# A change to a kernel

A Trainium2 kernel in raw Bass. Each change is traced through the code before it is run; then its result is given, and at the end why.

## The inputs

From the reference program:

~~~python
D_MODEL = 1024
BATCH = 1
SEQ = 512
DEPTH = 1
DEC_BATCH = 8
DEC_SEQ = 4
PAST_LEN = 256
PAGE_SIZE = 128
A_HEADS = 4
A_DQK = 128
A_DV = 256
A_CHUNK = 64
B_HEADS = 16
B_KV = 4
B_REP = B_HEADS // B_KV
B_HD = 64
CMP_BLOCK = 64
SEL_BLOCK = 64
N_SEL = 16
WINDOW = 512
SEL_QBLOCK = 64
WIN_QBLOCK = 128
P_HEADS = 8
P_NKEYS = 128
P_EXPERTS = P_NKEYS * P_NKEYS
P_DKEY = 256
P_DHALF = P_DKEY // 2
P_TOPK = 16
P_TBLOCK = 256
DN_ALPHA = (2.0 * DEPTH) ** 0.25
DN_BETA = (8.0 * DEPTH) ** -0.25
LN_EPS = 1e-5
NEG = -1e30
SPLIT_SIZES = (A_HEADS * A_DQK, A_HEADS * A_DQK, A_HEADS * A_DV, A_HEADS, A_HEADS, A_HEADS * A_DV,
               B_HEADS * B_HD, 2 * B_KV * B_HD, 2 * B_KV * B_HD, 2 * B_KV * B_HD, 3 * B_HEADS)
D_IN = sum(SPLIT_SIZES)
kernel_name = "hybrid_mlstm_nsa_peer_step"
~~~

The reference program's inputs, by name, type and shape:

~~~text
x_prompt: float32 [1, 512, 1024]
x_sample: float32 [8, 4, 1024]
cache_cmp_kv: float32 [20, 128, 2, 4, 64]
cache_slc_kv: float32 [20, 128, 2, 4, 64]
cache_win_kv: float32 [8, 256, 2, 4, 64]
state_C: float32 [8, 4, 128, 256]
state_n: float32 [8, 4, 128]
state_m: float32 [8, 4]
page_table: int32 [8, 2]
w_in: float32 [1024, 5688]
b_in: float32 [5688]
norm_a_g: float32 [1024]
nsa_pe: float32 [2, 64, 64]
nsa_w_cmp: float32 [2, 64, 64, 64]
w_br_a: float32 [1024, 1024]
w_br_b: float32 [1024, 1024]
w_merge: float32 [1024, 2048]
w_out: float32 [1024, 1024]
ln1_g: float32 [1024]
ln1_b: float32 [1024]
peer_wq: float32 [1024, 2048]
peer_keys: float32 [8, 2, 128, 128]
peer_u: float32 [16384, 1024]
peer_v: float32 [16384, 1024]
ln2_g: float32 [1024]
ln2_b: float32 [1024]
~~~

## The kernel

This version passes the check below. Parts that the changes do not touch are left out, as marked.

~~~python
import itertools
from contextlib import ExitStack
import numpy as np
import concourse.bass as bass
from concourse import mybir
ALU = mybir.AluOpType
ACT = mybir.ActivationFunctionType
AX = mybir.AxisListType
F32 = mybir.dt.float32
F32R = mybir.dt.float32r
I32 = mybir.dt.int32
U32 = mybir.dt.uint32
P = 128
D = 1024
DC = D // P
TP = 512
DB, DS = 8, 4
TS = DB * DS
T = TP + TS
# ... lines 20 to 22 left out
NT = 5
ROWS = [P] * 4 + [TS]
HALF = T // 2
# ... lines 26 to 28 left out
AH, DQK, DV = 4, 128, 256
BH, KV, REP, HD = 16, 4, 4, 64
CB = 64
# ... lines 32 to 42 left out
    def add(self, k=1):
# ... lines 44 to 56 left out
def place(nc):
    def at(name, off, shape, dt=F32):
        return nc.alloc_sbuf_tensor_at(name, shape, dt, offset=SB0 + 4 * off)
    s = Names()
    s.at = at
    s.ident = at("ident", 0, [P, P])
# ... lines 63 to 69 stand in the diff
    s.bq_new = at("bq_new", 5632, [P, BH // 2, T])
    s.bqT = at("bqT", 1280, [P, BH // 2, T])
    s.kslT = at("kslT", 14336, [P, KV, T])
# ... lines 73 to 81 left out
    s.kT = at("kT", 27904, [P, AH, T])
    s.kn = at("kn", 30080, [P, NT, AH * DQK])
# ... lines 84 to 89 stand in the diff
    return s
TILES = ([("k", i) for i in range(4)] + [("ig", 0)] + [("v", 0), ("v", 1)] + [("bq", i) for i in range(8)]
         + [("cmp", i) for i in range(4)] + [("slc", 0), ("slc", 1), ("win", 0), ("win", 1), ("sv", 0)]
         + [("o", i) for i in range(8)] + [("q", i) for i in range(4)])
FIRST_COL = {"q": 0, "k": 512, "v": 1024, "ig": -1, "o": 2056, "bq": 3080, "cmp": 4104, "slc": 4616, "win": 5128, "sv": -1}
# ... lines 95 to 98 left out
GC = 2
NGR = DC // GC
WARM = 22
def stage_project(nc, s, io):
    at = s.at
    w0 = s.free
    w_raw = at("w_raw", w0, [P, 3, DC * P])
    w_lo = at("w_lo", w0, [P, 3, DC * P], F32R)
    w_hi = at("w_hi", w0 + 3072, [P, 2, DC * P], F32R)
    stage = at("stage", w0 + 5120, [P, 2, T])
    rbias = at("row_bias", w0 + 6208, [P, 3, 512])
    cbias = at("col_bias", w0 + 7744, [P, 40])
# ... lines 111 to 116 stand in the diff
        group_at.append(ng)
        unit_at.append(nu)
# ... lines 119 to 128 left out
    dve_units = [u - act_units[u] for u in range(nu + 1)]
    group_tile = [k for k, (name, i) in enumerate(TILES) for _ in range(NGR if name in ROW_BLOCKS else 1)]
    row_no = {("v", 0): 0, ("v", 1): 1, ("sv", 0): 2}
    cmp0, ig_tile, k_last = TILES.index(("cmp", 0)), TILES.index(("ig", 0)), TILES.index(("k", 3))
    sem = Semaphores(nc)
    with ExitStack() as ctx:
# ... lines 135 to 137 left out
        xh_done, xl_done, wh_done, wl_done, load_used = (sem("pj_xh"), sem("pj_xl"), sem("pj_wh"), sem("pj_wl"),
                                                         sem("pj_used"))
        proj_psum, dve_done, act_done = sem("proj_psum"), sem("proj_dve"), sem("proj_act")
        turn_psum, turn_done = sem("turn_psum"), sem("turn_done")
        stage_out = [sem("stage_out0"), sem("stage_out1")]
# ... lines 143 to 148 stand in the diff
        def wait_used(eng, g):
            k = group_tile[g]
            name, q = TILES[k][0], g - group_at[k]
            if name not in ROW_BLOCKS:
                eng.wait_ge(proj_psum, unit_at[k] + 2)
            elif q == NGR - 1:
                eng.wait_ge(proj_psum, unit_at[k] + NT)
            else:
                eng.wait_ge(load_used, (NGR - 1) * row_no[TILES[k]] + q + 1)
# ... lines 158 to 178 left out
        def _(pe):
            def free(u):
# ... lines 181 to 184 left out
                else:
                    pe.wait_ge(dve_done, dve_units[u - 5])
            def tile(k):
# ... lines 188 to 192 left out
                for dc in range(DC):
                    if k == 0:
                        pe.wait_ge(xl_done, dc + 1)
                    for half in range(2):
                        t0, nt = TSPLIT[half]
                        out, toks = gm[0:n, (u + half) % 6, 0:nt], slice(t0, t0 + nt)
                        hi, lo = w_hi[:, g % 2, dc * P:dc * P + n], w_lo[:, g % 3, dc * P:dc * P + n]
                        pe.matmul(out, hi, s.xTh[:, dc, toks], start=(dc == 0), stop=False)
                        pe.matmul(out, hi, s.xTl[:, dc, toks], start=False, stop=False)
                        last = pe.matmul(out, lo, s.xTh[:, dc, toks], start=False, stop=(dc == DC - 1))
                        if dc == DC - 1:
                            last.then_inc(proj_psum, 1)
            def rows_block(k):
                for q in range(NGR):
# ... lines 207 to 222 stand in the diff
                            last.then_inc(load_used, 1)
            def turn_gates():
                pe.wait_ge(ident_ready, 1)
                pe.wait_ge(dve_done, dve_units[unit_at[ig_tile] + 2])
                for t in range(NT):
                    r = ROWS[t]
# ... lines 229 to 243 stand in the diff
                pe.transpose(tr[:, 0, 0:P], s.ident[:, :], s.ident[:, :])
            for k, (name, i) in enumerate(TILES):
# ... lines 246 to 254 left out
        def _(dve):
            dve.memset(s.vn[:, :, :, DV:DV + 1], 1.0).then_inc(ones_set, 1)
            def low(g):
                dve.wait_ge(wh_done, g + 1)
                dve.tensor_tensor(w_lo[:, g % 3, :], w_raw[:, g % 3, :], w_hi[:, g % 2, :].bitcast(F32),
                                  ALU.subtract).then_inc(wl_done, 1)
            low(0)
            for dc in range(DC):
                dve.wait_ge(xh_done, dc + 1)
                dve.tensor_tensor(s.xTl[:, dc, :], x_raw[:, dc, :], s.xTh[:, dc, :].bitcast(F32), ALU.subtract)\
                   .then_inc(xl_done, 1)
            scale = {"q": 1.0, "k": DQK ** -0.5, "bq": -HD ** -0.5}
            kdup = 0
            for k, (name, i) in enumerate(TILES):
                g1 = group_at[k] + (NGR if name in ROW_BLOCKS else 1)
# ... lines 270 to 282 stand in the diff
                            dve.tensor_tensor(s.vn[0:rows, t, 2 * i:2 * i + 2, 0:DV],
                                              src.rearrange("p (h d) -> p h d", h=2),
                                              add.rearrange("p (h d) -> p h d", h=2), ALU.add).then_inc(dve_done, 1)
                        else:
                            dve.tensor_tensor(s.vsl[0:rows, t, :], src[:, 0:256], add[:, 0:256], ALU.add)
                            dve.tensor_tensor(s.vwi[0:rows, t, :], src[:, 256:512], add[:, 256:512], ALU.add)\
                               .then_inc(dve_done, 1)
                    continue
                bcol = cbias[:, tile_at[k]:tile_at[k] + 1]
                for half in range(2):
                    t0, nt = TSPLIT[half]
                    toks = slice(t0, t0 + nt)
# ... lines 295 to 299 left out
                    dve.wait_ge(proj_psum, u + half + 1)
                    if name == "ig":
                        dve.tensor_scalar(s.irow[:, toks], src[0:AH, :], bcol[0:AH, :], None, ALU.add)
                        dve.tensor_scalar(s.frow[:, toks], src[32:32 + AH, :], bcol[32:32 + AH, :], None, ALU.add)
                        dve.tensor_scalar(gatT[:, toks], src[GATE_ROW:NIG, :], bcol[GATE_ROW:NIG, :], None, ALU.add)\
                           .then_inc(dve_done, 1)
                    elif name in ("slc", "win"):
                        keys = s.kslT if name == "slc" else s.kwiT
# ... lines 308 to 322 left out
                if name in ("slc", "win"):
                    dve.wait_ge(dve_done, dve_units[u + 2])
                    keys = s.kslT if name == "slc" else s.kwiT
                    dve.tensor_copy(keys[HD:P, 2 * i, :], keys[0:HD, 2 * i, :])
                    dve.tensor_copy(keys[0:HD, 2 * i + 1, :], keys[HD:P, 2 * i + 1, :]).then_inc(keys_done, 1)
        @block.scalar
        def _(act):
# ... lines 330 to 334 left out
            def turned_gates():
                act.wait_ge(turn_psum, 1)
# ... lines 337 to 345 stand in the diff
                act.copy(s.xTh[:, dc, :], x_raw[:, dc, :]).then_inc(xh_done, 1)
            for k, (name, i) in enumerate(TILES):
# ... lines 348 to 353 left out
                if name in ACT_TILES:
# ... lines 355 to 360 left out
                    for half in range(2):
                        t0, nt = TSPLIT[half]
                        act.wait_ge(proj_psum, u + half + 1)
# ... lines 364 to 374 left out
        def _(pool):
            step = Count()
            def link(ins):
                ins.then_inc(const_step, 1)
                pool.wait_ge(const_step, step.add())
            pool.memset(s.ones[:, :], 1.0)
            link(pool.memset(s.ident[:, :], 0.0))
            pool.affine_select(out=s.ident[:, :], in_=s.ident[:, :], compare_op=ALU.not_equal, fill=1.0, base=0,
                               pattern=[[-1, P]], channel_multiplier=1).then_inc(ident_ready, 1)
            link(pool.affine_select(out=s.upper[:, :], in_=s.ones[:, :], compare_op=ALU.is_ge, fill=0.0, base=0,
                                    pattern=[[1, P]], channel_multiplier=-1))
            pr = s.pairs[:, :].rearrange("s (b t) -> s b t", b=DB)
            link(pool.affine_select(out=pr, in_=s.ones[0:TS, 0:TS].rearrange("s (b t) -> s b t", b=DB),
                                    compare_op=ALU.is_ge, fill=0.0, base=0,
# ... lines 389 to 401 stand in the diff
                    for c in range(2):
                        pool.dma_start(io.s_win_kT[c * P:(c + 1) * P, :, 0:PAST - DS],
                                       io.cache_win_kT[c * P:(c + 1) * P, :, DS:PAST]).then_inc(win_copy, 16)
                    pool.dma_start(io.s_win_v[:, 0:PAST - DS, :],
                                   io.cache_win_kv[:, DS:PAST, 1].rearrange("b t g d -> b t (g d)")).then_inc(win_copy, 16)
                if name == "cmp":
                    pool.wait_ge(act_done, act_units[unit_at[k] + 2])
                    pool.dma_start(io.cmp_T[i * P:(i + 1) * P, 0:T], stage[:, i % 2, :]).then_inc(stage_out[i % 2], 16)
                elif (name, i) in (("slc", 1), ("win", 1)):
                    keys, out = (s.kslT, io.slc_kT) if name == "slc" else (s.kwiT, io.win_kT)
                    pool.wait_ge(keys_done, 2 if name == "slc" else 4)
                    pool.dma_start(out.rearrange("(g d) t -> d g t", g=KV), keys[0:HD, :, :]).then_inc(rows_out, 16)
                    if name == "win":
                        for g in range(KV):
                            pool.dma_start(io.s_win_kT[g * HD:(g + 1) * HD, :, PAST - DS:PAST],
                                           keys[0:HD, g, TP:T].rearrange("d (b t) -> d b t", b=DB)).then_inc(rows_out, 16)
                elif name == "sv":
                    pool.wait_ge(dve_done, dve_units[unit_at[k] + NT])
# ... lines 420 to 422 left out
                    pool.dma_start(io.s_win_v[:, PAST - DS:PAST, :], s.vwi[0:TS, 4, :]).then_inc(rows_out, 16)
# ... lines 424 to 442 left out
    at = s.at
# ... lines 444 to 447 left out
def stage_mlstm(nc, s, io):
    place_compress(s)
    at, r4 = s.at, s.free
    c0 = at("c0", r4, [P, 2, DB, DV + 1])
    ew = at("ew", r4 + 4128, [P, 1280])
# ... lines 453 to 460 stand in the diff
    mrow, brow = at("mrow", r4 + 8416, [AH, T]), at("brow", r4 + 8960, [AH, T])
    lfrow, arow = at("lfrow", r4 + 4128, [AH, T]), at("arow", r4 + 4672, [AH, T])
    keep, lift = at("keep_mask", r4 + 6080, [AH, T]), at("lift_mask", r4 + 7392, [AH, T])
    small = [r4 + 9504]
    def tiny(name, shape):
        off, size = small[0], int(np.prod(shape[1:]))
        small[0] += -(-size // 8) * 8
        return at(name, off, shape)
# ... lines 469 to 475 stand in the diff
    pn = tiny("pn", [P, AH])
    mv = tiny("mv", [P, AH, NT, 2])
    st6 = tiny("st6", [P, NT, 6])
    den = tiny("den", [P, AH, NT])
    rec = tiny("rec", [P, AH, NT])
# ... lines 481 to 492 stand in the diff
    GT = 2 * DC
# ... lines 494 to 501 stand in the diff
    sem = Semaphores(nc)
    with ExitStack() as ctx:
        f_abs, f_log, masks, lf_ready, m_ready, cols_psum, cols_read, an_ready, wt_ready = (
            sem("f_abs"), sem("f_log"), sem("seg_masks"), sem("lf_ready"), sem("m_ready"), sem("cols_psum"),
            sem("cols_read"), sem("an_ready"), sem("wt_ready"))
        m_bcast, dist_ready, weight_ready, scores, p_ready = (sem("m_bcast"), sem("dist_ready"), sem("weight_ready"),
                                                              sem("ml_scores"), sem("p_ready"))
        prep_ready, kws_done, kw_ready, c0_ready, c_psum, pc_ready, pn_done = (
            sem("prep_ready"), sem("kws_done"), sem("kw_ready"), sem("c0_ready"), sem("c_psum"), sem("pc_ready"),
            sem("pn_done"))
        out_psum, out_act, out_dve, upd_psum, upd_used, c_new = (sem("out_psum"), sem("out_act"), sem("out_dve"),
                                                                 sem("upd_psum"), sem("upd_used"), sem("c_new"))
        chain, var_ready, sqrt_done, scale_ready, norm_dve, norm_act = (sem("ml_chain"), sem("var_ready"), sem("sqrt_done"),
# ... lines 515 to 520 stand in the diff
        gwh_done, gwl_done, g_psum, g_evac, bq_in = (sem("gw_high"), sem("gw_low"), sem("gate_psum"), sem("gate_evac"),
                                                     sem("bq_in"))
        g_sent = [sem("g_sent0"), sem("g_sent1")]
# ... lines 524 to 529 stand in the diff
        def _(sp):
            def load_c(h):
                if h >= 2:
                    sp.wait_ge(c_sent[h % 2], 16)
                sp.dma_start(c0[:, h % 2, :, 0:DV], io.state_C[:, h].rearrange("b p v -> p b v")).then_inc(c_in[h % 2], 16)
# ... lines 535 to 540 left out
            sp.dma_start(s.cmp_table[:, :], io.page_table.rearrange("b n -> (b n)").unsqueeze(0)).then_inc(table_in, 16)
# ... lines 542 to 567 left out
        def _(pool):
            def low(n):
                pool.wait_ge(gwh_done, n - 1)
                pool.tensor_tensor(gw_lo[:, n % 3, :, :], gw_raw[:, n % 3, :, :], gw_hi[:, n % 2, :, :].bitcast(F32),
# ... lines 572 to 586 stand in the diff
            pool.memset(keep[:, TP:T:DS], 0.0)
# ... lines 588 to 593 stand in the diff
            pool.dma_start(io.p_m.rearrange("a h -> h a"), brow[:, TP - 1:TP], allow_slow_non_contiguous=True).then_inc(small_out, 16)
            pool.dma_start(io.s_m.rearrange("b h -> h b"),
                           brow[:, TP:T].rearrange("h (b t) -> h b t", b=DB)[:, :, DS - 1],
# ... lines 597 to 600 left out
            for h in range(AH):
                for n in done_tiles((h, "c")):
                    if n + 2 < GT:
# ... lines 604 to 610 stand in the diff
                pool.wait_ge(c_new, h + 1)
                pool.dma_start(io.s_C[:, h].rearrange("b p v -> p b v"), c0[:, h % 2, :, 0:DV]).then_inc(c_sent[h % 2], 16)
# ... lines 613 to 623 left out
        def _(pe):
            def fill(key):
                for step in range(*fill_at[key]):
                    u, dc = step // 8, step % 8
                    n, half = u // 2, u % 2
                    t0, nt = TSPLIT[half]
                    out, toks = ps[:, 1, 0:nt], slice(t0, t0 + nt)
                    if dc == 0:
                        if n >= 2:
                            pe.wait_ge(gwl_done, n - 1)
                        if u:
                            pe.wait_ge(g_evac, u)
                    pe.matmul(out, gw_hi[:, n % 2, dc, :], s.xTh[:, dc, toks], start=(dc == 0), stop=False)
                    pe.matmul(out, gw_hi[:, n % 2, dc, :], s.xTl[:, dc, toks], start=False, stop=False)
                    last = pe.matmul(out, gw_lo[:, n % 3, dc, :], s.xTh[:, dc, toks], start=False, stop=(dc == DC - 1))
                    if dc == DC - 1:
                        last.then_inc(g_psum, 1)
            def slot(k):
                if k >= 2:
# ... lines 643 to 645 left out
                    else:
                        pe.wait_ge(out_dve, 2 * h + 1 + x // 5)
                return ps[:, 6 + k % 2, :]
            fill("scan")
            pe.wait_ge(m_ready, 1)
# ... lines 651 to 659 stand in the diff
            pe.wait_ge(n0_in, 16)
            pe.transpose(ps[:, 5, TS:2 * TS], n0[:, :], s.ident[0:TS, 0:TS]).then_inc(cols_psum, 1)
            fill("cols")
            pe.wait_ge(cols_read, 1)
            pe.wait_ge(an_ready, 2)
            for h in range(AH):
                if h:
                    pe.wait_ge(upd_used, DB * h)
# ... lines 668 to 681 left out
                for i in range(4):
                    last = pe.matmul(ps[:, 5, 0:DV + 1], kw[:, i, :], s.vn[:, i, h, :], start=(i == 0), stop=(i == 3))
                last.then_inc(c_psum, 1)
                pe.wait_ge(prep_ready, h + 1)
# ... lines 686 to 693 stand in the diff
                    if k == 0:
                        pe.wait_ge(p_ready, h + 1)
                    out = slot(6 * h + 1 + k)
                    for i in range(j + 1):
                        last = pe.matmul(out[:, 0:DV + 1], ew[:, offs[i] + (j - i) * P:offs[i] + (j - i + 1) * P],
                                         s.vn[:, i, h, :], start=(i == 0), stop=(i == j))
# ... lines 700 to 715 stand in the diff
            pe.wait_ge(upd_used, DB * AH)
            pe.transpose(ps[0:TS, 5, 0:DQK], nout[:, :, :].rearrange("p b h -> p (b h)"), s.ident[:, :])
            pe.transpose(ps[0:AH, 4, 0:DQK], pn[:, :], s.ident[:, :]).then_inc(n_turned, 1)
# ... lines 719 to 735 left out
        def _(dve):
            step = Count()
            def link(ins):
                ins.then_inc(chain, 1)
                dve.wait_ge(chain, step.add())
# ... lines 741 to 746 left out
            link(dve.tensor_tensor(arow[:, :], s.irow[:, :], brow[:, :], ALU.subtract))
            link(dve.tensor_tensor_scan(mrow[:, :], lift[:, :], arow[:, :], 0.0, ALU.add, ALU.max))
            dve.wait_ge(m0_in, 16)
            ms = mrow[:, TP:T].rearrange("h (b t) -> h b t", b=DB)
            m0b = m0[:, :].unsqueeze(2).broadcast_to([AH, DB, DS])
# ... lines 752 to 765 stand in the diff
                dve.wait_ge(m_bcast, h + 1)
                if h:
                    dve.wait_ge(out_psum, 6 * h)
                for i in range(4):
                    dve.tensor_scalar(ew[:, offs[i]:offs[i] + widths[i]], ps[:, 0, i * P:TP], an[:, i, h:h + 1], 0.0,
                                      ALU.subtract, ALU.max).then_inc(dist_ready, 1)
# ... lines 772 to 776 left out
                dve.tensor_tensor(kw[:, :, :], s.kn[:, 0:4, h * DQK:(h + 1) * DQK],
                                  wt[:, :, h:h + 1].broadcast_to([P, 4, DQK]), ALU.mult).then_inc(kw_ready, 1)
                dve.wait_ge(c_in[h % 2], 16 * (h // 2 + 1))
                dve.tensor_copy(c0[:, h % 2, :, DV:DV + 1], n0T[:, :, h:h + 1]).then_inc(c0_ready, 1)
# ... lines 781 to 783 left out
                link(dve.tensor_tensor(ews[:, :], ews[:, :], s.pairs[:, :], ALU.mult))
                dve.wait_ge(scores, h + 1)
                for i in range(4):
                    bank, o = score_at[i]
                    dst = ew[:, offs[i]:offs[i] + widths[i]]
# ... lines 789 to 795 stand in the diff
                link(last)
# ... lines 797 to 810 stand in the diff
            dve.wait_ge(s.pe_in, 16)
            dve.tensor_copy(s.cmpX[:, :, :, KV * 8], s.cmp_pe[:, :, :])
            dve.wait_ge(out_act, 4 * AH)
            parts = [(P, slice(0, 4)), (TS, slice(4, 5))]
# ... lines 815 to 858 left out
        def _(act):
# ... lines 860 to 873 left out
            act.activation(lfrow[:, :], lfrow[:, :], ACT.Exp, scale=-1.0).then_inc(f_log, 1)
            act.wait_ge(f_log, 1)
            act.activation(lfrow[:, :], lfrow[:, :], ACT.Ln, bias=1.0).then_inc(f_log, 1)
            gates("scan")
# ... lines 878 to 884 stand in the diff
            gates("cols")
            for h in range(AH):
                for i in range(5):
                    act.wait_ge(dist_ready, 5 * h + i + 1)
                    x = ew[:, offs[i]:offs[i] + widths[i]] if i < 4 else ews[:, :]
                    act.activation(x, x, ACT.Exp, scale=-1.0).then_inc(weight_ready, 1)
                gates((h, "c"))
                act.wait_ge(c_psum, h + 1)
                act.copy(s.kn[:, 0:4, h * DQK:h * DQK + 64], ps[:, 5, 0:DV].rearrange("p (a b) -> p a b", a=4))\
                   .then_inc(pc_ready, 1)
                act.copy(pn[:, h:h + 1], ps[:, 5, DV:DV + 1]).then_inc(pn_done, 1)
                for k, j in enumerate((3, 2, 1, 0)):
# ... lines 897 to 903 stand in the diff
            act.activation(rstd[0:TS, :, 4], rstd[0:TS, :, 4], ACT.Sqrt).then_inc(sqrt_done, 1)
            act.wait_ge(scale_ready, 1)
            for j in range(NT):
                r = ROWS[j]
# ... lines 908 to 913 left out
    at = s.at
# ... lines 915 to 934 left out
def stage_compress(nc, s, io):
    place_attention(s)
    at, a0 = s.at, s.att + 2560
# ... lines 938 to 951 left out
    sem = Semaphores(nc)
    with ExitStack() as ctx:
# ... lines 954 to 957 left out
        ps = ctx.enter_context(nc.psum_tensor("ps_c", [P, 8, 512], F32))
# ... lines 959 to 966 left out
        def _(pool):
            pool.affine_select(out=s.hm[:, :], in_=s.ones[:, 0:BH], compare_op=ALU.is_ge, fill=0.0, base=0,
                               pattern=[[-8, BH]], channel_multiplier=1).then_inc(masks, 1)
            pool.wait_ge(masks, 1)
            pool.affine_select(out=s.hm[:, :], in_=s.hm[:, :], compare_op=ALU.is_ge, fill=0.0, base=7,
                               pattern=[[8, BH]], channel_multiplier=-1)
# ... lines 973 to 989 left out
            pool.affine_select(out=s.dist[:, :], in_=s.dist[:, :], compare_op=ALU.is_ge, fill=BIG, base=384,
                               pattern=[[-1, TP]], channel_multiplier=1).then_inc(dist_made, 1)
            pool.affine_select(out=s.valid[:, :, :], in_=s.ones[:, 0:32].rearrange("p (i n) -> p i n", i=4),
                               compare_op=ALU.is_ge, fill=0.0, base=1 - CB, pattern=[[P, 4], [-CB, 8]],
                               channel_multiplier=1)
            pool.affine_select(out=s.cdist[:, :, :], in_=s.cdist[:, :, :], compare_op=ALU.is_ge, fill=BIG, base=1 - CB,
                               pattern=[[P, 4], [-CB, 8]], channel_multiplier=1)
# ... lines 997 to 1023 left out
        def _(dve):
            step = Count()
            def link(ins):
                ins.then_inc(chain, 1)
                dve.wait_ge(chain, step.add())
# ... lines 1029 to 1065 left out
            keys = s.kcB[:, 16:16 + KV * 32].rearrange("p (g x) -> p g x", x=32)
# ... lines 1067 to 1095 left out
    at = s.at
# ... lines 1097 to 1110 left out
def stage_attend(nc, s, io):
    place_merge(s)
    at, a0 = s.at, s.att
# ... lines 1114 to 1144 left out
    sem = Semaphores(nc)
    with ExitStack() as ctx:
# ... lines 1147 to 1157 left out
        ps = ctx.enter_context(nc.psum_tensor("ps_a", [P, 8, 512], F32))
# ... lines 1159 to 1183 left out
        def _(pool):
# ... lines 1185 to 1191 left out
            pool.affine_select(out=sel[:, :, :, :], in_=sel[:, :, :, :], compare_op=ALU.is_equal, fill=0.0, base=0,
                               pattern=[[-8, 4], [0, BH], [-1, 8]], channel_multiplier=1).then_inc(sel_ready, 1)
# ... lines 1194 to 1320 left out
        def _(dve):
            step = Count()
            def link(ins):
                ins.then_inc(chain, 1)
                dve.wait_ge(chain, step.add())
# ... lines 1326 to 1330 left out
            def flat(x):
# ... lines 1332 to 1514 left out
def stage_merge(nc, s, io):
    at = s.at
# ... lines 1517 to 1520 left out
    sem = Semaphores(nc)
    with ExitStack() as ctx:
# ... lines 1523 to 1526 left out
        ps = ctx.enter_context(nc.psum_tensor("ps_g", [P, 8, 512], F32))
# ... lines 1528 to 1544 left out
        def _(pe):
            def product(u, m):
                q, half = u // 2, u % 2
                toks = slice(half * HALF, (half + 1) * HALF)
# ... lines 1549 to 1591 left out
        def _(dve):
# ... lines 1593 to 1600 left out
            for u in range(2 * DC):
                ec, half = u // 2, u % 2
                toks = slice(half * HALF, (half + 1) * HALF)
# ... lines 1604 to 1641 left out
    at = s.at
# ... lines 1643 to 1656 left out
    sem = Semaphores(nc)
# ... lines 1658 to 1664 left out
        ps = ctx.enter_context(nc.psum_tensor("ps_n", [P, 8, 512], F32))
# ... lines 1666 to 1769 left out
            def link(ins):
                ins.then_inc(chain, 1)
                dve.wait_ge(chain, step.add())
# ... lines 1773 to 1861 left out
        last = dve.max(out=t[:, 0:8], in_=v)
    link(last)
    for v, t, i in zip(values, tops, idxs):
        last = dve.max_index(out=i[:, 0:8], in_max=t[:, 0:8], in_values=v)
# ... lines 1866 to 1868 left out
        last = dve.match_replace(out=v, in_to_replace=t[:, 0:8], in_values=v, imm_value=-3.4e38)
    link(last)
    for v, t in zip(values, tops):
        last = dve.max(out=t[:, 8:16], in_=v)
    link(last)
    for v, t, i in zip(values, tops, idxs):
        last = dve.max_index(out=i[:, 8:16], in_max=t[:, 8:16], in_values=v)
# ... lines 1876 to 1883 left out
def stage_peer(nc, s, io):
    at = s.at
# ... lines 1886 to 1941 left out
    fold = at("fold", 52880, [P, TS])
# ... lines 1943 to 1987 left out
    sem = Semaphores(nc)
# ... lines 1989 to 2015 left out
        ps = ctx.enter_context(nc.psum_tensor("ps_e", [P, 8, 512], F32))
# ... lines 2017 to 2430 left out
            def link(ins):
                ins.then_inc(chain, 1)
                dve.wait_ge(chain, step.add())
# ... lines 2434 to 2807 left out
    tiles, cols, rows = [], [], []
# ... lines 2809 to 2855 left out
    cmp = out["cmp_T"].T.reshape(T, 2, KV, HD)
# ... lines 2857 to 2859 left out
    rows = [a[0:TP].reshape(1, TP, 2, KV, HD) for a in (cmp, slc, win)]
# ... lines 2861 to 2863 left out
~~~

## The check

Each version is built for the chip and then run in the instruction-level simulator with its race detector on. The run must end, and the outputs must be finite and agree with the reference within bounds. A version can fail by a data race, a semaphore race, a deadlock, NaN or inf, wrong values, a read of memory that it has not written, or a refusal by the build. The simulator fills memory that was never written with NaN and refuses most reads of bytes that still belong to an earlier tile.

## Change 1, to the kernel above

~~~diff
--- before.py
+++ after.py
@@ -63,7 +63,7 @@
     s.ones = at("ones", 128, [P, P])
     s.upper = at("upper", 256, [P, P])
     s.pairs = at("pairs", 384, [TS, TS])
-    s.member = at("member", 416, [TS, DB])
+    s.inside = at("inside", 416, [P, 4, 2])
     s.head_row = at("head_row", 424, [AH, AH, P])
     s.xTh = at("xT_hi", 1280, [P, DC, T], F32R)
     s.xTl = at("xT_lo", 9984, [P, DC, T], F32R)
@@ -84,6 +84,7 @@
     s.vn = at("vn", 32640, [P, NT, AH, DV + 1])
     s.oT = at("oT", 37848, [P, DC, T])
     s.yaT = at("yaT", 5632, [P, DC, T])
+    s.fold = at("sample_fold", 42320, [P, TS])
     s.free = 42968
     s.irow = at("irow", s.free + 8416, [AH, T])
     s.frow = at("frow", s.free + 8960, [AH, T])
@@ -111,6 +112,8 @@
     gcol = at("gcol", w0 + 7784, [P, DC])
     x_raw = at("x_raw", 9984, [P, DC, T])
     gatT = at("gatT", w0 + 7792, [48, T])
+    xs_hi, xs_lo = at("xs_hi", 5632, [P, DC, P], F32R), at("xs_lo", 6656, [P, DC, P], F32R)
+    kT4 = at("kT4", 42448, [P, AH, P])
     group_at, unit_at, tile_at, turn_at = [], [], [], {}
     ng = nu = nt = 0
     for name, i in TILES:
@@ -143,6 +146,7 @@
         stage_read, keys_done, gcol_in, o_scaled = sem("stage_read"), sem("keys_done"), sem("gcol_in"), sem("o_scaled")
         ones_set, win_copy, rows_out = sem("ones_set"), sem("win_copy"), sem("rows_out")
         const_step, ident_ready = sem("const_step"), sem("ident_ready")
+        xs_ready, k4_ready = sem("xs_ready"), sem("k4_ready")
         gm = ctx.enter_context(nc.psum_tensor("ps_proj", [P, 6, 512], F32))
         tr = ctx.enter_context(nc.psum_tensor("ps_turn", [P, 2, 512], F32))
         block = ctx.enter_context(nc.Block())
@@ -207,16 +211,24 @@
                     g = group_at[k] + q
                     pe.wait_ge(wl_done, g + 1)
                     for t in range(NT):
-                        rows, u = ROWS[t], unit_at[k] + t
+                        u = unit_at[k] + t
                         if q == 0:
                             free(u)
+                            if t == 4:
+                                pe.wait_ge(xs_ready, 2)
                         for c in range(GC):
-                            toks = slice(t * P, t * P + rows)
-                            out, dc = gm[0:rows, u % 6, :], GC * q + c
+                            dc, r = GC * q + c, P
                             hi, lo = w_hi[:, g % 2, c * 512:(c + 1) * 512], w_lo[:, g % 3, c * 512:(c + 1) * 512]
-                            pe.matmul(out, s.xTh[:, dc, toks], hi, start=(dc == 0), stop=False)
-                            pe.matmul(out, s.xTh[:, dc, toks], lo, start=False, stop=False)
-                            last = pe.matmul(out, s.xTl[:, dc, toks], hi, start=False, stop=(dc == DC - 1))
+                            if t < 4:
+                                xh, xl = s.xTh[:, dc, t * P:t * P + P], s.xTl[:, dc, t * P:t * P + P]
+                            elif TILES[k][0] == "v":
+                                xh, xl = xs_hi[:, dc, :], xs_lo[:, dc, :]
+                            else:
+                                xh, xl, r = s.xTh[:, dc, TP:T], s.xTl[:, dc, TP:T], TS
+                            out = gm[0:r, u % 6, :]
+                            pe.matmul(out, xh, hi, start=(dc == 0), stop=False)
+                            pe.matmul(out, xh, lo, start=False, stop=False)
+                            last = pe.matmul(out, xl, hi, start=False, stop=(dc == DC - 1))
                         if q == NGR - 1:
                             last.then_inc(proj_psum, 1)
                         elif t == NT - 1:
@@ -229,15 +241,17 @@
                     last = pe.transpose(tr[0:r, 1, t * 48:(t + 1) * 48], gatT[:, t * P:t * P + r], s.ident[0:48, 0:48])
                 last.then_inc(turn_psum, 1)
             def turn_keys(t):
-                r = ROWS[t]
                 if t == 0:
                     pe.wait_ge(dve_done, dve_units[unit_at[k_last] + 2])
                 elif t == 1:
                     pe.wait_ge(turn_done, 1)
                 else:
                     pe.wait_ge(turn_done, t)
+                if t == 4:
+                    pe.wait_ge(k4_ready, 1)
                 for h in range(AH):
-                    last = pe.transpose(tr[0:r, t % 2, h * P:(h + 1) * P], s.kT[:, h, t * P:t * P + r], s.ident[:, :])
+                    keys = s.kT[:, h, t * P:t * P + P] if t < 4 else kT4[:, h, :]
+                    last = pe.transpose(tr[:, t % 2, h * P:(h + 1) * P], keys, s.ident[:, :])
                 last.then_inc(turn_psum, 1)
             pe.wait_ge(ident_ready, 1)
             for _ in range(WARM):
@@ -270,13 +284,16 @@
                 for g in range(group_at[k] + 1, min(g1 + 1, NGROUPS)):
                     low(g)
                 u = unit_at[k]
+                if name == "cmp" and i == 1:
+                    dve.tensor_copy(kT4[:, :, :].rearrange("p h (r t) -> p h r t", r=4),
+                                    s.kT[:, :, TP:T].unsqueeze(2).broadcast_to([P, AH, 4, TS])).then_inc(k4_ready, 1)
                 if k == 0:
                     dve.wait_ge(b_in, 16)
                 if name == "v" or name == "sv":
                     b = row_no[name, i]
                     dve.wait_ge(r_in, 48)
                     for t in range(NT):
-                        rows = ROWS[t]
+                        rows = P if name == "v" else ROWS[t]
                         dve.wait_ge(proj_psum, u + t + 1)
                         src, add = gm[0:rows, (u + t) % 6, :], rbias[0:rows, b, :]
                         if name == "v":
@@ -337,9 +354,8 @@
                 act.copy(s.gat[:, 0:4, :], tr[:, 1, 0:192].rearrange("p (t n) -> p t n", t=4))
                 act.copy(s.gat[0:TS, 4, :], tr[0:TS, 1, 192:240]).then_inc(turn_done, 1)
             def turned_keys(t):
-                r = ROWS[t]
                 act.wait_ge(turn_psum, t + 2)
-                act.copy(s.kn[0:r, t, :], tr[0:r, t % 2, :]).then_inc(turn_done, 1)
+                act.copy(s.kn[:, t, :], tr[:, t % 2, :]).then_inc(turn_done, 1)
             high(0)
             for dc in range(DC):
                 act.wait_ge(x_in[dc], 16)
@@ -389,13 +405,18 @@
                                     pattern=[[-DS, DB], [0, DS]], channel_multiplier=1))
             link(pool.affine_select(out=pr, in_=pr, compare_op=ALU.is_ge, fill=0.0, base=0,
                                     pattern=[[DS, DB], [1, DS]], channel_multiplier=-1))
-            link(pool.affine_select(out=s.member[:, :], in_=s.ones[0:TS, 0:DB], compare_op=ALU.is_ge, fill=0.0,
-                                    base=0, pattern=[[-DS, DB]], channel_multiplier=1))
-            link(pool.affine_select(out=s.member[:, :], in_=s.member[:, :], compare_op=ALU.is_ge, fill=0.0,
-                                    base=DS - 1, pattern=[[DS, DB]], channel_multiplier=-1))
+            pool.wait_ge(ident_ready, 1)
+            link(pool.tensor_tensor(s.fold[:, :], s.ident[:, 0:TS], s.ident[:, TS:2 * TS], ALU.add))
+            link(pool.tensor_tensor(s.fold[:, :], s.fold[:, :], s.ident[:, 2 * TS:3 * TS], ALU.add))
+            link(pool.tensor_tensor(s.fold[:, :], s.fold[:, :], s.ident[:, 3 * TS:P], ALU.add))
             for h in range(AH):
                 link(pool.affine_select(out=s.head_row[:, h, :], in_=s.ones[0:AH, :], compare_op=ALU.is_equal,
                                         fill=0.0, base=-h, pattern=[[0, P]], channel_multiplier=1))
+            pool.wait_ge(dve_done, dve_units[unit_at[2]])
+            pool.wait_ge(xl_done, DC)
+            for out, x in ((xs_hi, s.xTh), (xs_lo, s.xTl)):
+                pool.tensor_copy(out[:, :, :].rearrange("p c (r t) -> p c r t", r=4),
+                                 x[:, :, TP:T].unsqueeze(2).broadcast_to([P, DC, 4, TS])).then_inc(xs_ready, 1)
             for k, (name, i) in enumerate(TILES):
                 if (name, i) == ("bq", 0):
                     pool.wait_ge(dve_done, dve_units[unit_at[k] + 2])
@@ -453,8 +474,9 @@
     offs, widths = [0, 512, 896, 1152], [512, 384, 256, 128]
     ews = at("ews", r4 + 5408, [TS, TS])
     kw = at("kw", r4 + 5440, [P, 4, DQK])
-    kws = at("kws", r4 + 5952, [TS, DQK])
-    kwb = at("kwb", r4 + 6080, [TS, DB, DQK])
+    kws = at("kws", r4 + 5952, [P, DQK])
+    kwb = at("kwb", r4 + 6080, [P, 2, DQK])
+    rows4 = at("rows4", r4 + 6624, [AH, 3, P])
     qb = at("qb", r4 + 7104, [P, DB * 36])
     hn4 = at("hn4", r4 + 7392, [TS, AH * DV])
     hn = at("hn", 25728, [P, 4, AH * DV])
@@ -469,7 +491,7 @@
     an = tiny("an", [P, NT, AH])
     en = tiny("en", [P, NT, AH])
     wt = tiny("wt", [P, 4, AH])
-    wsi = tiny("wsi", [TS, 2, AH])
+    wsi = tiny("wsi", [P, 2, AH])
     ab = tiny("ab", [P, AH, DB])
     n0T = tiny("n0T", [P, DB, AH])
     nout = tiny("nout", [P, DB, AH])
@@ -481,12 +503,11 @@
     rstd = tiny("rstd", [P, AH, NT])
     nbias = tiny("nbias", [P, AH, NT])
     m0 = tiny("m0", [AH, DB])
-    srow = tiny("srow", [AH, 2, TS])
     abr = tiny("abr", [AH, DB])
-    wsl = tiny("wsl", [TS, AH])
+    wsl = tiny("wsl", [P, AH])
     n0 = at("n0", 1000, [DB * AH, DQK])
     nrow = at("nrow", 1128, [DB * AH, DQK])
-    nds = at("nds", r4 + 9976, [TS, DV + 1])
+    nds = at("nds", r4 + 9976, [P, DV + 1])
     pnrow = at("pnrow", r4 + 4128, [AH, DQK])
     gw_raw, gw_lo, gw_hi = s.gw_raw, s.gw_lo, s.gw_hi
     gst = at("gate_stage", 8704, [P, 2, T])
@@ -494,8 +515,7 @@
     fill_at, filled = {}, 0
     for key, steps in ([("scan", 24), ("cols", 8)] +
                        [((h, k), n) for h in range(AH)
-                        for k, n in (("c", 16), ("e3", 8), ("e2", 4), ("e1", 4), ("e0", 4), ("g", 4), ("u1", 3), ("u2", 3),
-                                     ("u3", 2), ("end", 8))]):
+                        for k, n in (("c", 16), ("e3", 8), ("e2", 4), ("e1", 4), ("e0", 4), ("g", 4), ("u", 8), ("end", 8))]):
         fill_at[key] = (filled, filled + steps)
         filled += steps
     assert filled == 16 * GT
@@ -515,6 +535,7 @@
                                                                         sem("scale_ready"), sem("norm_dve"), sem("norm_act"))
         n_turned, n_copied, y_psum, y_done = sem("n_turned"), sem("n_copied"), sem("y_psum"), sem("y_done")
         table_in = sem("cmp_table_in")
+        marks = sem("sample_marks")
         m0_in, n0_in, small_out, c_out = sem("m0_in"), sem("n0_in"), sem("small_out"), sem("c_out")
         c_in, c_sent = [sem("c_in0"), sem("c_in1")], [sem("c_sent0"), sem("c_sent1")]
         gw_in = s.gw_in
@@ -524,6 +545,7 @@
         ps = ctx.enter_context(nc.psum_tensor("ps_m", [P, 8, 512], F32))
         block = ctx.enter_context(nc.Block())
         score_at = [(2, 0), (3, 0), (4, 0), (4, 256)]
+        update_bank = [0, 5, 2, 3]
         def done_tiles(key):
             return range(fill_at[key][0] // 16, fill_at[key][1] // 16)
         @block.sync
@@ -572,15 +594,15 @@
                                    ALU.subtract).then_inc(gwl_done, 1)
             def prepare(h):
                 if h:
-                    pool.wait_ge(upd_psum, DB * h)
+                    pool.wait_ge(upd_psum, 2 * h)
                     pool.wait_ge(out_psum, 6 * (h - 1) + 1)
-                pool.tensor_scalar(kws[:, :], s.kn[0:TS, 4, h * DQK:(h + 1) * DQK], wsi[:, 0, h:h + 1], None, ALU.mult)\
+                pool.tensor_scalar(kws[:, :], s.kn[:, 4, h * DQK:(h + 1) * DQK], wsi[:, 0, h:h + 1], None, ALU.mult)\
                     .then_inc(kws_done, 1)
                 pool.tensor_copy(qb[:, :].rearrange("p (b x) -> p b x", b=DB)[:, :, 0:DS],
                                  s.qT[:, h, TP:T].rearrange("p (b t) -> p b t", b=DB))
                 pool.wait_ge(kws_done, h + 2)
-                pool.tensor_tensor(kwb[:, :, :], kws[:, :].unsqueeze(1).broadcast_to([TS, DB, DQK]),
-                                   s.member[:, :].unsqueeze(2).broadcast_to([TS, DB, DQK]), ALU.mult).then_inc(prep_ready, 1)
+                pool.tensor_tensor(kwb[:, :, :], kws[:, :].unsqueeze(1).broadcast_to([P, 2, DQK]),
+                                   s.inside[:, 0, :].unsqueeze(2).broadcast_to([P, 2, DQK]), ALU.mult).then_inc(prep_ready, 1)
             pool.memset(keep[:, :], 1.0).then_inc(masks, 1)
             pool.memset(lift[:, :], 0.0).then_inc(masks, 1)
             pool.wait_ge(masks, 2)
@@ -588,6 +610,18 @@
             pool.memset(lift[:, TP:T:DS], -BIG).then_inc(masks, 1)
             pool.memset(qb[:, :], 0.0).then_inc(kws_done, 1)
             pool.wait_ge(kws_done, 1)
+            flat = s.inside[:, :, :].rearrange("p r i -> p (r i)")
+            pool.affine_select(out=s.inside[:, :, :], in_=s.ones[:, 0:8].rearrange("p (r i) -> p r i", r=4),
+                               compare_op=ALU.is_ge, fill=0.0, base=0, pattern=[[-36, 4], [-16, 2]],
+                               channel_multiplier=1).then_inc(marks, 1)
+            pool.wait_ge(marks, 1)
+            pool.affine_select(out=s.inside[:, :, :], in_=s.inside[:, :, :], compare_op=ALU.is_ge, fill=0.0, base=DS - 1,
+                               pattern=[[36, 4], [16, 2]], channel_multiplier=-1).then_inc(marks, 1)
+            pool.wait_ge(marks, 2)
+            pool.tensor_tensor(flat[:, 0:4], flat[:, 0:4], flat[:, 4:8], ALU.add).then_inc(marks, 1)
+            pool.wait_ge(marks, 3)
+            pool.tensor_tensor(flat[:, 0:2], flat[:, 0:2], flat[:, 2:4], ALU.add).then_inc(marks, 1)
+            pool.wait_ge(marks, 4)
             for n in done_tiles("scan"):
                 low(n + 2)
             pool.wait_ge(cols_read, 1)
@@ -604,7 +638,7 @@
                         low(n + 2)
                 pool.wait_ge(pc_ready, h + 1)
                 pool.dma_start(io.p_C[0, h].rearrange("p (a b) -> p a b", a=4), s.kn[:, 0:4, h * DQK:h * DQK + 64]).then_inc(c_out, 16)
-                for k in ("e3", "e2", "e1", "e0", "g", "u1", "u2", "u3", "end"):
+                for k in ("e3", "e2", "e1", "e0", "g", "u", "end"):
                     for n in done_tiles((h, k)):
                         if n + 2 < GT:
                             low(n + 2)
@@ -651,9 +685,10 @@
             for j in range(NT):
                 r = ROWS[j]
                 pe.transpose(ps[0:r, 4, 4 * j:4 * j + 4], brow[:, j * P:j * P + r], s.ident[0:AH, 0:AH])
-                pe.transpose(ps[0:r, 4, 32 + 4 * j:36 + 4 * j], arow[:, j * P:j * P + r], s.ident[0:AH, 0:AH])
+                pe.transpose(ps[:, 4, 32 + 4 * j:36 + 4 * j], arow[:, j * P:j * P + P] if j < 4 else rows4[:, 0, :],
+                             s.ident[0:AH, 0:AH])
             for i in range(2):
-                pe.transpose(ps[0:TS, 4, 20 + 4 * i:24 + 4 * i], srow[:, i, :], s.ident[0:AH, 0:AH])
+                pe.transpose(ps[:, 4, 20 + 4 * i:24 + 4 * i], rows4[:, 1 + i, :], s.ident[0:AH, 0:AH])
             for h in range(AH):
                 pe.matmul(ps[:, 5, h * DB:(h + 1) * DB], s.head_row[:, h, :], abr[:, :], start=True, stop=True)
                 pe.matmul(ps[:, 5, 64 + h:65 + h], s.head_row[:, h, :], mrow[:, TP - 1:TP], start=True, stop=True)
@@ -686,8 +721,9 @@
                 pe.wait_ge(c0_ready, h + 1)
                 out = slot(6 * h)
                 for b in range(DB):
-                    last = pe.matmul(out[0:TS, 0:DV + 1], qb[:, b * TS:(b + 1) * TS], c0[:, h % 2, b, :],
-                                     start=(b == 0), stop=(b == DB - 1))
+                    r = TS * (b % 4)
+                    last = pe.matmul(out[r:r + TS, 0:DV + 1], qb[:, b * TS:(b + 1) * TS], c0[:, h % 2, b, :],
+                                     start=(b < 4), stop=(b >= 4))
                 last.then_inc(out_psum, 1)
                 for k, j in enumerate((3, 2, 1, 0)):
                     fill((h, f"e{j}"))
@@ -700,16 +736,20 @@
                     last.then_inc(out_psum, 1)
                 fill((h, "g"))
                 out = slot(6 * h + 5)
-                pe.matmul(out[0:TS, 0:DV + 1], ews[:, :], s.vn[0:TS, 4, h, :], start=True, stop=True).then_inc(out_psum, 1)
+                pe.matmul(out[0:TS, 0:DV + 1], ews[:, :], s.vn[0:TS, 4, h, :], start=True, stop=False)
+                pe.wait_ge(out_dve, 2 * h + 1)
+                pe.matmul(out[0:TS, 0:DV + 1], s.fold[:, :], nds[:, :], start=False, stop=True).then_inc(out_psum, 1)
                 pe.wait_ge(pc_ready, h + 1)
                 pe.wait_ge(pn_done, h + 1)
-                for b in range(DB):
-                    if b >= 2:
-                        pe.wait_ge(upd_used, DB * h + b - 1)
-                    pe.matmul(ps[:, 5 * (1 - b % 2), 0:DV + 1], kwb[:, b, :], s.vn[0:TS, 4, h, :], start=True, stop=True)\
-                      .then_inc(upd_psum, 1)
-                    if b in (1, 3, 5):
-                        fill((h, f"u{b // 2 + 1}"))
+                for i in range(2):
+                    if i:
+                        pe.wait_ge(upd_used, DB * h + 4)
+                    for g in range(4):
+                        r = slice(TS * g, TS * g + TS)
+                        last = pe.matmul(ps[:, update_bank[g], 0:DV + 1], kwb[r, i, :], s.vn[r, 4, h, :], start=True, stop=True)
+                    last.then_inc(upd_psum, 1)
+                    if i == 0:
+                        fill((h, "u"))
                 fill((h, "end"))
             pe.wait_ge(c_new, AH)
             pe.wait_ge(pn_done, AH)
@@ -752,14 +792,16 @@
             link(dve.tensor_tensor(ms, ms, m0b, ALU.max))
             dve.tensor_tensor(brow[:, :], brow[:, :], mrow[:, :], ALU.add)
             mtb = ms[:, :, DS - 1:DS].broadcast_to([AH, DB, DS])
-            dve.tensor_copy(srow[:, 0, :].rearrange("h (b t) -> h b t", b=DB), mtb)
-            dve.tensor_tensor(srow[:, 1, :].rearrange("h (b t) -> h b t", b=DB), m0b, ms, ALU.subtract)
+            dve.tensor_copy(rows4[:, 0, :].rearrange("h (r t) -> h r t", r=4), arow[:, TP:T].unsqueeze(1).broadcast_to([AH, 4, TS]))
+            for g in range(4):
+                r = slice(TS * g, TS * g + TS)
+                dve.tensor_copy(rows4[:, 1, r].rearrange("h (b t) -> h b t", b=DB), mtb)
+                dve.tensor_tensor(rows4[:, 2, r].rearrange("h (b t) -> h b t", b=DB), m0b, ms, ALU.subtract)
             dve.tensor_tensor(abr[:, :], m0[:, :], ms[:, :, DS - 1], ALU.subtract).then_inc(m_ready, 1)
             dve.wait_ge(cols_psum, 1)
-            dve.tensor_copy(an[:, 0:4, :], ps[:, 4, 32:48].rearrange("p (j h) -> p j h", j=4))
-            link(dve.tensor_copy(an[0:TS, 4, :], ps[0:TS, 4, 48:52]))
+            link(dve.tensor_copy(an[:, :, :], ps[:, 4, 32:52].rearrange("p (j h) -> p j h", j=NT)))
             dve.tensor_tensor(wt[:, :, :], an[:, 0:4, :], ps[:, 5, 64:68].unsqueeze(1).broadcast_to([P, 4, AH]), ALU.subtract)
-            dve.tensor_tensor(wsl[:, :], an[0:TS, 4, :], ps[0:TS, 4, 20:24], ALU.subtract).then_inc(an_ready, 1)
+            dve.tensor_tensor(wsl[:, :], an[:, 4, :], ps[:, 4, 20:24], ALU.subtract).then_inc(an_ready, 1)
             dve.tensor_copy(n0T[:, :, :].rearrange("p b h -> p (b h)"), ps[:, 5, TS:2 * TS]).then_inc(an_ready, 1)
             dve.wait_ge(an_ready, 2)
             for h in range(AH):
@@ -789,7 +831,7 @@
                     dve.tensor_tensor(dst, ps[:, bank, o:o + widths[i]], dst, ALU.mult)
                 dve.tensor_tensor(ews[:, :], ps[0:TS, 4, 384:384 + TS], ews[:, :], ALU.mult).then_inc(p_ready, 1)
                 dve.wait_ge(out_psum, 6 * h + 1)
-                dve.tensor_scalar(nds[:, :], ps[0:TS, 6, 0:DV + 1], wsi[:, 1, h:h + 1], None, ALU.mult).then_inc(out_dve, 1)
+                dve.tensor_scalar(nds[:, :], ps[:, 6, 0:DV + 1], wsi[:, 1, h:h + 1], None, ALU.mult).then_inc(out_dve, 1)
                 for k, j in enumerate((3, 2, 1, 0)):
                     dve.wait_ge(out_act, 4 * h + k + 1)
                     last = dve.bn_stats(st6[:, j, :], s.vn[:, j, h, 0:DV])
@@ -797,14 +839,14 @@
                 for j in range(4):
                     dve.bn_aggr(mv[:, h, j, :], st6[:, j, :])
                 for b in range(DB):
-                    dve.wait_ge(upd_psum, DB * h + b + 1)
+                    dve.wait_ge(upd_psum, 2 * h + b // 4 + 1)
                     dve.scalar_tensor_tensor(out=c0[:, h % 2, b, :], in0=c0[:, h % 2, b, :], scalar=ab[:, h, b:b + 1],
-                                             in1=ps[:, 5 * (1 - b % 2), 0:DV + 1], op0=ALU.mult, op1=ALU.add)\
+                                             in1=ps[:, update_bank[b % 4], 0:DV + 1], op0=ALU.mult, op1=ALU.add)\
                        .then_inc(upd_used, 1)
                 dve.wait_ge(upd_used, DB * (h + 1))
                 dve.tensor_copy(nout[:, :, h:h + 1], c0[:, h % 2, :, DV:DV + 1]).then_inc(c_new, 1)
                 dve.wait_ge(out_psum, 6 * h + 6)
-                dve.tensor_tensor(s.vn[0:TS, 4, h, :], ps[0:TS, 7, 0:DV + 1], nds[:, :], ALU.add).then_inc(out_dve, 1)
+                dve.tensor_copy(s.vn[0:TS, 4, h, :], ps[0:TS, 7, 0:DV + 1]).then_inc(out_dve, 1)
                 dve.wait_ge(out_dve, 2 * h + 2)
                 link(dve.bn_stats(st6[0:TS, 4, :], s.vn[0:TS, 4, h, 0:DV]))
                 dve.bn_aggr(mv[0:TS, h, 4, :], st6[0:TS, 4, :])
@@ -878,7 +920,7 @@
             act.wait_ge(an_ready, 2)
             act.activation(en[:, 0:4, :], ps[:, 4, 0:16].rearrange("p (j h) -> p j h", j=4), ACT.Exp, scale=-1.0)
             act.activation(en[0:TS, 4, :], ps[0:TS, 4, 16:20], ACT.Exp, scale=-1.0)
-            act.activation(wsi[:, 1, :], ps[0:TS, 4, 24:28], ACT.Exp)
+            act.activation(wsi[:, 1, :], ps[:, 4, 24:28], ACT.Exp)
             act.activation(ab[:, :, :], ps[:, 5, 0:TS].rearrange("p (h b) -> p h b", h=AH), ACT.Exp)
             act.activation(wsi[:, 0, :], wsl[:, :], ACT.Exp).then_inc(cols_read, 1)
             act.activation(wt[:, :, :], wt[:, :, :], ACT.Exp).then_inc(wt_ready, 1)
@@ -897,7 +939,7 @@
                     gates((h, f"e{j}"))
                     act.wait_ge(out_psum, 6 * h + 2 + k)
                     act.copy(s.vn[:, j, h, :], ps[:, 6 + (k + 1) % 2, 0:DV + 1]).then_inc(out_act, 1)
-                for k in ("g", "u1", "u2", "u3", "end"):
+                for k in ("g", "u", "end"):
                     gates((h, k))
             act.wait_ge(var_ready, 2)
             act.activation(rstd[:, :, 0:4], rstd[:, :, 0:4], ACT.Sqrt)
~~~

### Trace

1. The hunks, in order.
 - Place: `member` becomes `inside` [P,4,2] at 416; `fold` [P,32] at 42320.
 - Project tiles: `xs_hi`/`xs_lo` [P,8,128] at 5632/6656; `kT4` [P,4,128] at 42448.
 - Semaphores `xs_ready`, `k4_ready`.
 - `rows_block`: for v at t=4, stationary from `xs_*`, 128 rows; new wait.
 - `turn_keys(4)` reads `kT4`; DVE writes `kT4` at cmp 1; v bias over 128 rows; `turned_keys` copies 128 rows.
 - Pool: `fold` built, `xs_*` copied.
 - mLSTM tiles: `kws`, `kwb` [P,2,128], `rows4` r4+6624, `wsi`, `wsl`, `nds` on 128 partitions; `srow` gone.
 - `fill_at`: u1..u3 become u. `marks`, `update_bank`.
 - Pool `prepare`, `inside` built. PE transposes, strip outputs, fold matmul, updates in banks 0,5,2,3. DVE and ACT follow.

2. Space. `inside` takes 416..424; `pairs` ends at 384+32=416 and `head_row` starts at 424. `oT` ends at 37848+4352=42200; `fold` is 42320..42352 and `kT4` 42448..42960, below `s.free` 42968. Any hidden name in 42200..42968 stands in lines left out. `rows4` is 6624..7008, inside the old `kwb` span (6080..7104). `keep_mask` ends at 6624, `qb` starts at 7104. `kwb` now ends at 6336. It still overlays `keep`, but `prepare` comes after the scan that reads `keep`, since its `wsi` follows `cols_read`. The tiny area shrinks, so `nds` at 9976 stays clear.

3. Who writes `xs_hi`, and does `bq_new`, also at 5632, destroy it? Pool waits `xl_done` 8; DVE waited `xh_done` before each low part, so both sources are complete. Copies are [P,8,4,32] with step 0 in r: column 32r+t holds token TP+t. PE waits `xs_ready` 2 at t=4. `bq` tile 0 is written only after `proj_psum` of a unit issued after v 1, and the Trainium skill's PSUM page says matmuls start and complete in program order. The overwrite is ordered.

4. Can the Pool wait close a cycle? `dve_units[unit_at[2]]` is the count after units 0..3, tiles k0 and k1. PE meets `xs_ready` first at v 0, after k0..k3 and ig, so k0 and k1 need nothing from the Pool copies. The wait on `ident_ready` before `fold` follows Pool's own increment. `fold[p,t]` is the sum of four identity strips, 1 where p mod 32 = t. No cycle.

5. `kT4`: DVE copies the `kT` tail at the top of cmp 1. Is the same-engine read of `kT` ordered? PE unit u waits `dve_done` for u-5, and DVE waits `proj_psum` of v and bq units after that, so k3's units (6 and 7) are complete. Where `turn_keys(4)` falls is in left-out lines. If it stood before cmp 0 ended, `low` at cmp 1 could starve it. The six turns use two banks in sequence, and `cmp0` is the printed anchor; nothing printed puts turn 4 that early. The transpose writes 128 rows by 128 columns per head, and `kn[:, 4, :]` is written whole.

6. v rows: `gm[0:128]`, `rbias[0:128]` and `vn[0:128, 4]` are all written; the ones column is set on all partitions. sv keeps 32 rows. The result is four copies of the decode rows in `vn` and `kn`.

7. `inside`: first select keeps p ≥ 36r+16i, second keeps p ≤ 36r+16i+3. For r=0: 0, 16; r=1: 36, 52; r=3: 108..111, 124..127. Flat index is 2r+i; adding 4:8 into 0:4, then 2:4 into 0:2, leaves the sum over r in `inside[:,0,i]`. Each Pool step waits `marks` 1, 2, 3, 4. Strip g has ones at sample 4i+g, matching rows 4(4i+g) of that strip. Correct.

8. Columns: `rows4` is written by DVE before the `m_ready` increment on `abr`; `arow` and `ms` were linked. Transposes of [4,128] give [128,4] at columns 48..51, 20..23 and 24..27 of bank 4, apart from `brow` at 0..19. `an[:, :, :]` reads 32:52, all written on 128 partitions. `wsl` and `wsi` are then defined everywhere.

9. Inter-sample outputs: `out[r:r+TS]`, b=0..7 gives strips 0,32,64,96,0,32,64,96, with start for b<4. Does one start clear another strip? The Trainium skill's PSUM page gives the zero region as bank times the written quadrants, so the four groups are independent. All 128 rows of bank 6 get data. `qb` window b holds 36b..36b+3 at local columns 4b..4b+3, zeros elsewhere. F32 operands at column tiles 0..96 are legal starts.

10. Fold: bank 7 gets `ews` with start, then waits `out_dve` 2h+1, the increment of `nds`; h=0 needs 1, h=3 needs 7. DVE issues `nds` after `out_psum` 6h+1, already given. No cycle. Overwrite of `nds` at h+1 waits `out_psum` 6(h+1)+1, after the fold matmul. The K=32 and K=128 matmuls share array rows and an ordered group, so this is not two separate row tiles in one bank.

11. Updates: each i writes four row tiles into banks 0,5,2,3. Same-bank row tiles are the hazard named on the PSUM page; here the banks differ. Were the score readers of banks 2 and 3 finished? PE waited `p_ready` h+1 before e3. Bank 5 has `pc_ready` and `pn_done`; bank 0's distance reads precede `p_ready` on DVE. i=1 waits `upd_used` 8h+4, four drained banks. DVE b=0 waits 2h+1, b=3 the same, b=4 and b=7 2h+2; for h=3 the last is 8. The next head waits `upd_used` DB*h before its first PE writes to these banks.

12. Does the `vn[0:TS,4,h]` overwrite hit the update operands? It stands after the b loop, so after `upd_psum` 2h+2. `kwb` for the next head waits `upd_psum` 2h, counted against two increments per head. Both close.

13. Fill: per head 16+8+4+4+4+4+8+8=56, total 32+224=256=16·16, so the assertion holds. u spans offsets 72..80 in each head's count measured with the 32 offset, a whole unit of eight. PE, Pool and ACT lists all use `u`. Completed tiles per boundary match the old end of u3, so gate waits are met.

14. Weighing: the riskiest new accesses are the update matmuls in score banks 2 and 3, closed by `p_ready` and `upd_used`. Residual risk lies in hidden residents near 42200..42968 and the hidden turn position. The printed lines give no failure, so a pass is forecast.

Verdict before the run: it passes the check (chance of passing: 82 in 100).

### Result

The version passed the check. It also gave the right result on a Trainium2 chip.

## Why change 1 passed

A near version failed with a data race:

~~~text
RaceCondition: Single-core race (core 0)
WRITE(irow_75) without proper synchronization with prior op WRITE(xs_hi_86) which is Pool instruction #19, but this WRITE is only synchronized with Pool instructions through #8.
Prior Instruction I-2860 :  PL TensorCopy wait:S[pj_xl]>=8 out=[dt.float32r@xs_hi_86_set:[[1024, 128], [1, 1024]]] in=[dt.float32r@xT_hi_55_set+512:[[4352, 128], [544, 8], [0, 4], [1, 32]]]  update:S[xs_ready]++1
[cut]
~~~

From that version to this one (the hunks that bear on the fault; 3 others are left out):

~~~diff
--- before.py
+++ after.py
@@ -113,7 +113,6 @@
     x_raw = at("x_raw", 9984, [P, DC, T])
     gatT = at("gatT", w0 + 7792, [48, T])
-    xs_hi = at("xs_hi", w0 + 8336, [P, DC, P], F32R)
-    xs_lo = [at(f"xs_lo{i}", a, [P, n, P], F32R) for i, (a, n) in enumerate(((w0 + 9360, 6), (42448, 2)))]
-    kT4 = at("kT4", w0 + 8336, [P, AH, P])
+    xs_hi, xs_lo = at("xs_hi", 5632, [P, DC, P], F32R), at("xs_lo", 6656, [P, DC, P], F32R)
+    kT4 = at("kT4", 42448, [P, AH, P])
     group_at, unit_at, tile_at, turn_at = [], [], [], {}
     ng = nu = nt = 0
@@ -417,8 +415,7 @@
             pool.wait_ge(dve_done, dve_units[unit_at[2]])
             pool.wait_ge(xl_done, DC)
-            for out, x, dcs in ((xs_hi, s.xTh, slice(0, DC)), (xs_lo[0], s.xTl, slice(0, 6)), (xs_lo[1], s.xTl, slice(6, DC))):
-                n = dcs.stop - dcs.start
+            for out, x in ((xs_hi, s.xTh), (xs_lo, s.xTl)):
                 pool.tensor_copy(out[:, :, :].rearrange("p c (r t) -> p c r t", r=4),
-                                 x[:, dcs, TP:T].unsqueeze(2).broadcast_to([P, n, 4, TS])).then_inc(xs_ready, 1)
+                                 x[:, :, TP:T].unsqueeze(2).broadcast_to([P, DC, 4, TS])).then_inc(xs_ready, 1)
             for k, (name, i) in enumerate(TILES):
                 if (name, i) == ("bq", 0):
~~~

The easiest place to break is where the staged decode rows live. `s.free` is 42968 and `w0 = s.free`, so the near version's `xs_hi` at `w0 + 8336` spans free+8336 to free+9360. `s.irow` (free+8416 to free+8960) lies wholly inside it.

The DVE writes `s.irow` at tile ig. TILES puts ig before v, and PE first waits on `xs_ready` in v, so nothing makes that DVE write wait for the Pool copy. The message names exactly this pair: `irow_75` against `xs_hi_86`, Pool synchronized only through #8.

The passing line, `xs_hi, xs_lo = at("xs_hi", 5632, ...), at("xs_lo", 6656, ...)`, covers 5632 to 7680, inside `bq_new` (5632 to 9984). The bq tiles come after both v tiles. PE waits `pe.wait_ge(xs_ready, 2)` before reading the copies, and a bq result needs a later `proj_psum` count. The PSUM skill page says matmuls complete in program order. The lines that write `bq_new` are left out, so that end is likely, not printed.

`kT4` also moves from `w0 + 8336`, which overlapped `s.irow`, to 42448..42960, below `s.free`; the message does not show that overlap's effect. The deciding rule, that overlapping bytes need an ordering, comes from the message; the addresses come from the code.

The trace in hindsight. The forecast was right. Step 3 decided it: it tied reuse of 5632 to `xs_ready` 2 and the later bq units. Step 2 checked the totals without naming `s.irow`, but the passing addresses stay clear of it. Step 5 rested on left-out lines for where turn 4 stands, and guessed from `cmp0`; step 3 rested on the left-out `bq_new` writes, and step 2 left hidden names in 42200..42968 open. The pass settles these for the simulator, and the chip run gave the right result. Recounted: 56 fill steps a head, 256 in all; `upd_psum` ends at 8; `out_dve` is 7 for the last fold.

To carry over. When a change places a new scratch tile at a hand-chosen offset, list every name whose words overlap it, and for each find the wait, drain or all-engine barrier that orders the first write of whichever of the two comes later against the writes and reads of the other.
